# A change to a kernel

A Trainium2 kernel in Tile for eight cores. Each change is traced through the code before it is run; then its result is given, and at the end why.

## The inputs

From the reference program:

~~~python
D_MODEL = 2048
BATCH = 1
SEQ = 256
DEPTH = 1
CHUNK = 64
WINDOW = 128
WINDOW_CHUNKS = WINDOW // CHUNK
ATTN_WIDTH = D_MODEL // 2
ATTN_HEAD_DIM = 64
ATTN_HEADS = ATTN_WIDTH // ATTN_HEAD_DIM
ATTN_KV_HEADS = max(1, ATTN_HEADS // 8)
ATTN_KV_WIDTH = ATTN_KV_HEADS * ATTN_HEAD_DIM
RET_WIDTH = D_MODEL - ATTN_WIDTH
RET_HEADS = 4
RET_HEAD_DIM = RET_WIDTH // RET_HEADS
D_MIX = ATTN_WIDTH + RET_WIDTH
D_FF = ((8 * D_MODEL // 3 + 255) // 256) * 256
ROPE_BASE = 10000.0
EPS = 1e-6
IN_SPLITS = (ATTN_WIDTH, ATTN_KV_WIDTH, ATTN_KV_WIDTH, RET_WIDTH, RET_WIDTH, RET_WIDTH, RET_WIDTH)
D_IN = sum(IN_SPLITS)
kernel_name = 'hybrid_swa_sink_retention_macaron'
_drawn_inputs = setup_float32
def setup_float32(seed: int = 0) -> dict:
    key = jax.random.key(0)
    ks = jax.random.split(key, 16)
    def normal(k, shape, scale):
        return jax.random.normal(k, shape, jnp.float32) * scale
    return {
        'x': normal(ks[0], (BATCH, SEQ, D_MODEL), 1.0),
        'norm_ffn1_w': 1.0 + normal(ks[1], (DEPTH, D_MODEL), 0.02),
        'ffn1_w_gate': normal(ks[2], (DEPTH, D_MODEL, D_FF), D_MODEL ** -0.5),
        'ffn1_w_up': normal(ks[3], (DEPTH, D_MODEL, D_FF), D_MODEL ** -0.5),
        'ffn1_w_down': normal(ks[4], (DEPTH, D_FF, D_MODEL), D_FF ** -0.5),
        'norm_mix_w': 1.0 + normal(ks[5], (DEPTH, D_MODEL), 0.02),
        'w_in': normal(ks[6], (DEPTH, D_MODEL, D_IN), D_MODEL ** -0.5),
        'attn_sinks': normal(ks[7], (DEPTH, ATTN_HEADS), 1.0),
        'ret_gn_w': 1.0 + normal(ks[8], (DEPTH, RET_WIDTH), 0.02),
        'w_out': normal(ks[9], (DEPTH, D_MIX, D_MODEL), D_MIX ** -0.5),
        'norm_ffn2_w': 1.0 + normal(ks[10], (DEPTH, D_MODEL), 0.02),
        'ffn2_w_gate': normal(ks[11], (DEPTH, D_MODEL, D_FF), D_MODEL ** -0.5),
        'ffn2_w_up': normal(ks[12], (DEPTH, D_MODEL, D_FF), D_MODEL ** -0.5),
        'ffn2_w_down': normal(ks[13], (DEPTH, D_FF, D_MODEL), D_FF ** -0.5),
        'norm_final_w': 1.0 + normal(ks[14], (D_MODEL,), 0.02),
    }
def setup_float32(seed=0):
    import zlib
    import numpy as np
    out = dict(_drawn_inputs(seed))
    spreads = {}
    factors = {'norm_ffn1_w': 5.322,
     'norm_mix_w': 3.399,
     'attn_sinks': 171.817,
     'ret_gn_w': 64.432,
     'norm_ffn2_w': 32.869,
     'norm_final_w': 21.64}
    for name, (base, spread) in spreads.items():
        noise = np.random.default_rng([zlib.crc32(name.encode()), seed]).standard_normal(out[name].shape)
        drawn = base * np.exp(spread * noise) if base else spread * noise
        out[name] = __import__('jax').numpy.asarray(drawn.astype(out[name].dtype))
    for name, factor in factors.items():
        out[name] = (out[name] * factor).astype(out[name].dtype)
    return out
def setup_inputs():
    return {k: jnp.asarray(v).astype(jnp.bfloat16) for k, v in setup_float32(0).items()}
~~~

## The kernel

This version passes the check below.

~~~python
import numpy as np
import ml_dtypes
import concourse.bass as bass
import concourse.tile as tile
from concourse import mybir
from contextlib import ExitStack
BF = mybir.dt.bfloat16
F32 = mybir.dt.float32
ACTF = mybir.ActivationFunctionType
ALU = mybir.AluOpType
AX = mybir.AxisListType
ET = mybir.EngineType
GRP = [list(range(8))]
D = 2048
KT = 16
EPS = 1e-6
def input_shard_spec():
    c8 = ("core_a", "core_b", "hbm")
    return {
        "ffn1_w_gate": (None, None, c8),
        "ffn1_w_up": (None, None, c8),
        "ffn1_w_down": (None, c8, None),
        "ffn2_w_gate": (None, None, c8),
        "ffn2_w_up": (None, None, c8),
        "ffn2_w_down": (None, c8, None),
    }
def _tables():
    s = np.arange(256, dtype=np.float64)
    inv = 10000.0 ** (-np.arange(0, 256, 2, dtype=np.float64) / 256.0)
    ang = inv[:, None] * s[None, :]
    trig = np.stack([np.cos(ang), np.sin(ang)], axis=1).astype(np.float32)
    gam = 1.0 - 2.0 ** (-5.0 - np.arange(4, dtype=np.float64))
    m = np.arange(128)[:, None]
    n = np.arange(128)[None, :]
    dec = np.zeros((4, 128, 2, 128), np.float32)
    for h in range(4):
        dec[h, :, 0, :] = np.where(n >= m, gam[h] ** np.maximum(n - m, 0), 0.0) / 16.0
        dec[h, :, 1, :] = gam[h] ** (n + 128 - m) / 16.0
    i = np.arange(128)
    ident = np.eye(128, dtype=np.float32)
    same_p = (i[:, None] % 16 == i[None, :] % 16).astype(np.float32)
    sel = np.zeros((128, 2, 32), np.float32)
    for a in range(2):
        sel[:, a, :] = (i[:, None] % 16 + a * 16 == np.arange(32)[None, :])
    e8 = np.zeros((128, 2, 128), np.float32)
    e8[:8, 0] = (i[None, :] // 16 == np.arange(8)[:, None])
    e8[:8, 1] = (i[None, :] % 8 == np.arange(8)[:, None])
    small = np.concatenate([ident, sel.reshape(128, 64), e8.reshape(128, 256)], axis=1).astype(ml_dtypes.bfloat16)
    perm = (i[:, None] == (i[None, :] % 8) * 16 + i[None, :] // 8)
    same_q = (i[:, None] // 8 == i[None, :] // 8)
    sel16 = (i[:, None] % 16 == np.arange(16)[None, :])
    identf = np.eye(128)
    sums = np.concatenate([same_p, same_q, 2.0 * perm, identf, sel16], axis=1).astype(np.float32)
    return trig.reshape(128, 512), dec.reshape(4, 128, 256), sums, small
def kernel(tc, ins, outs):
    nc = tc.nc
    trig_np, dec_np, samep_np, small_np = _tables()
    trig_d = nc.inline_tensor(trig_np, name="trig_tab")
    dec_d = nc.inline_tensor(dec_np, name="dec_tab")
    samep_d = nc.inline_tensor(samep_np, name="samep_tab")
    small_d = nc.inline_tensor(small_np, name="small_tab")
    pid = nc.partition_id()
    with ExitStack() as es:
        cst = es.enter_context(tc.tile_pool(name="cst", bufs=1))
        wp = es.enter_context(tc.tile_pool(name="wp", bufs=1))
        act = es.enter_context(tc.tile_pool(name="act", bufs=1))
        wk = es.enter_context(tc.tile_pool(name="wk", bufs=3))
        ps = es.enter_context(tc.tile_pool(name="ps", bufs=1, space=bass.MemoryType.PSUM))
        NB = {"gu": 5, "dn": 2, "ex": 1}
        def bank(tag, dtype=F32, shape=(128, 512), name=None):
            return ps.tile(list(shape), dtype, name=name or tag, tag=tag, bufs=NB[tag])
        es.enter_context(tc.manual_schedule(engines={ET.PE, ET.DVE, ET.Activation, ET.Pool, ET.SP}))
        paced = []
        def wload(out, in_, pace=0, after=None):
            i = nc.sync.dma_start(out=out, in_=in_)
            if after is None and pace and len(paced) >= pace:
                after = paced[-pace]
            if after is not None:
                tc.add_manual_dep(i.ins, after.ins.name,
                                  mybir.DependencyInfo(mybir.DependencyClass.Sync, mybir.DependencyReason.DATA),
                                  reason="bounded weight queue")
            paced.append(i)
            return i
        x = ins["x"][0]
        small = cst.tile([128, 448], BF, name="small")
        xin = [wk.tile([128, D], BF, name=f"xin{h}", tag="big4", bufs=5) for h in range(2)]
        nw3s = {0: cst.tile([16, 128], BF, name="nw3"), 16: cst.tile([32, 128], BF, name="nw2")}
        nc.sync.dma_start(out=xin[0][:, 0:1024], in_=x[0:128, 0:1024])
        nc.scalar.dma_start(out=small[:], in_=small_d[:, :])
        nc.scalar.dma_start(out=nw3s[0][:], in_=ins["norm_ffn1_w"].rearrange("o (k p) -> (o k) p", p=128))
        nc.sync.dma_start(out=xin[0][:, 1024:2048], in_=x[0:128, 1024:2048])
        ident = small[:, 0:128]
        sel = small[:, 128:192].rearrange("p (a c) -> p a c", a=2)
        e8 = [small[0:8, 192:320], small[0:8, 320:448]]
        def gu_weights(pref, pace, hook=None):
            g = ins[pref + "_w_gate"][0].rearrange("(k p) c -> p k c", p=128)
            u = ins[pref + "_w_up"][0].rearrange("(k p) c -> p k c", p=128)
            slabs = []
            for s in range(8):
                t = wp.tile([128, 2, 2, 704], BF, name=f"wgu{s}", tag=f"wgu{s}")
                p = pace + 1 if pace and s >= 4 else pace
                wload(t[:, :, 0, :], g[:, 2 * s:2 * s + 2, :], p)
                wload(t[:, :, 1, :], u[:, 2 * s:2 * s + 2, :], p)
                slabs.append(t)
                if hook is not None:
                    hook(s)
            return slabs
        def dn_weights(pref, pace):
            dn = ins[pref + "_w_down"][0]
            wd = []
            wdt = wp.tile([128, 2, 512], BF, name="wdt", tag="wdt")
            for q in range(4):
                t = wp.tile([128, 5, 512], BF, name=f"wd{q}", tag=f"wd{q}")
                src = dn[0:640, q * 512:(q + 1) * 512].rearrange("(t p) c -> p t c", p=128)
                if pace:
                    wload(t[:, 0:3, :], src[:, 0:3, :], pace)
                    wload(t[:, 3:5, :], src[:, 3:5, :], pace)
                else:
                    wload(t[:], src, pace)
                wd.append(t)
                if q == 0:
                    for b in range(2):
                        wload(wdt[b * 64:b * 64 + 64, :, :], dn[640:704, :].rearrange("p (a b c) -> p a b c", b=2, c=512)[:, :, b, :], pace)
            return wd, wdt
        def hook1(s):
            if s == 0:
                for c in (0, 1024):
                    nc.sync.dma_start(out=xin[1][:, c:c + 1024], in_=x[128:256, c:c + 1024])
            if s == 1:
                for j, nm in enumerate(("norm_mix_w", "norm_ffn2_w")):
                    nc.sync.dma_start(out=nw3s[16][j * 16:16 + j * 16, :], in_=ins[nm].rearrange("o (k p) -> (o k) p", p=128))
        S1 = gu_weights("ffn1", 0, hook1)
        samep = cst.tile([128, 528], F32, name="samep")
        nc.sync.dma_start(out=samep[:], in_=samep_d[:, :])
        identf, sel16 = samep[:, 384:512], samep[:, 512:528]
        nws = cst.tile([8, 256], BF, name="nws")
        nc.sync.dma_start(out=nws[:], in_=ins["norm_final_w"].rearrange("(g c) -> g c", c=256))
        hd = pid // 2
        kv = pid // 4
        wd1, wdt1 = dn_weights("ffn1", 0)
        trig = cst.tile([128, 2, 256], F32, name="trig")
        nc.sync.dma_start(out=trig[:], in_=trig_d[:, :].rearrange("p (a s) -> p a s", a=2))
        dec = cst.tile([128, 2, 128], F32, name="dec")
        nc.sync.dma_start(out=dec[:], in_=dec_d[bass.ds(hd, 1), :, :].rearrange("o p (a s) -> (o p) a s", a=2))
        gnw = cst.tile([128, 128], BF, name="gnw")
        nc.sync.dma_start(out=gnw[:], in_=ins["ret_gn_w"][0, bass.ds(pid * 128, 128)].partition_broadcast(128))
        snk = cst.tile([128, 2], BF, name="snk")
        nc.sync.dma_start(out=snk[:], in_=ins["attn_sinks"][0, bass.ds(pid * 2, 2)].partition_broadcast(128))
        xo = [cst.tile([128, 256], BF, name=f"xo{h}") for h in range(2)]
        for h in range(2):
            nc.sync.dma_start(out=xo[h][:], in_=x[bass.ds(pid * 16 + h * 128, 16), :].rearrange("p (g c) -> g p c", c=256))
        win = wp.tile([128, KT, 1088], BF, name="win")
        wi = ins["w_in"][0].rearrange("(k p) c -> p k c", p=128)
        segs = [(128, 1280 + hd * 256, 256), (384, 2304 + hd * 256, 256), (768, 3328 + pid * 128, 128),
                (0, pid * 128, 128), (640, 1024 + kv * 64, 64), (896, 1152 + kv * 64, 64),
                (960, 4352 + pid * 128, 128)]
        for lo, src, n in segs:
            step = 4 if n > 64 else 8
            for kk in range(0, KT, step):
                wload(win[:, kk:kk + step, lo:lo + n], wi[:, kk:kk + step, bass.ds(src, n)], 4)
        wout = wp.tile([128, 2, D], BF, name="wout")
        for j in range(2):
            for c in range(0, D, 1024):
                wload(wout[:, j, c:c + 1024], ins["w_out"][0, bass.ds(pid * 128 + j * 1024, 128), c:c + 1024], 3)
        g2 = ins["ffn2_w_gate"][0].rearrange("(k p) c -> p k c", p=128)
        u2 = ins["ffn2_w_up"][0].rearrange("(k p) c -> p k c", p=128)
        S2 = []
        def load2(s, a, after=None):
            if a == 0:
                S2.append(wp.tile([128, 2, 2, 704], BF, name=f"wgu{s}", tag=f"wgu{s}"))
            wload(S2[s][:, :, a, :], (g2, u2)[a][:, 2 * s:2 * s + 2, :], 3, after)
        for i in range(3):
            load2(i // 2, i % 2)
        zer = cst.tile([128, 128], BF, name="zer")
        nc.vector.memset(zer[:], 0.0)
        ones = cst.tile([128, 128], F32, name="ones")
        nc.vector.memset(ones[:], 1.0)
        eighth = cst.tile([128, 128], F32, name="eighth")
        nc.vector.memset(eighth[:], 0.125)
        mhalf = cst.tile([128, 16], F32, name="mhalf")
        nc.vector.memset(mhalf[:], -0.5)
        onesb = cst.tile([128, 128], BF, name="onesb")
        nc.gpsimd.memset(onesb[:], 1.0)
        qind = cst.tile([128, 128], BF, name="qind")
        kmask = cst.tile([128, 128], BF, name="kmask")
        nc.gpsimd.memset(qind[:], 0.0)
        nc.gpsimd.memset(kmask[:], 0.0)
        nc.gpsimd.memset(qind[:, 0:64], 1.0)
        nc.gpsimd.memset(kmask[:, 64:128], -1e30)
        selq = cst.tile([128, 8, 128], BF, name="selq")
        nc.gpsimd.memset(selq[:], 0.0)
        for g in range(8):
            nc.gpsimd.tensor_copy(selq[:, g, g::8], small[:, 128:144])
        def rsqrt(out, v):
            nc.gpsimd.tensor_tensor(out=out, in0=v, in1=mhalf[:, 0:v.shape[1]], op=ALU.pow)
        rs_buf = [act.tile([128, D], BF, name=f"rs{h}") for h in range(2)]
        ag_buf = [act.tile([128, 8, 16, KT], BF, name=f"ag{h}") for h in range(2)]
        st_buf = [act.tile([128, 8, 6], F32, name=f"st{h}") for h in range(2)]
        rb_buf = [act.tile([128, 8, 16], F32, name=f"rb{h}") for h in range(2)]
        rf_buf = act.tile([128, 8], F32, name="rf")
        shared = [t[:] for t in rs_buf + ag_buf + st_buf + rb_buf + [rf_buf]]
        cc = es.enter_context(tc.collective(replica_groups=GRP, shared_outs=shared, sems=28))
        sems = list(cc.sems)
        def gather(dst, src, pattern, kind):
            sem = sems.pop()
            n = cc.remote_dma_broadcast_einops(dst, src, remote_sem=sem, **{kind: pattern})
            cc.wait_inc(sem, n, acquire=[dst])
        mm = nc.tensor.matmul
        aw = cst.tile([128, 1], F32, name="aw")
        nc.scalar.activation(aw[:], mhalf[:, 0:1], ACTF.Square)
        warm = bank("ex")
        for i in range(18):
            mm(warm[:, 0:128], lhsT=zer[:], rhs=zer[:], start=True, stop=True)
        w1t = cst.tile([128, 16], F32, name="w1t")
        w2t = cst.tile([128, 32], F32, name="w2t")
        def norm_cols(dst, a, b, tag="ex"):
            pnw = bank(tag, BF, (128, b - a), "pnw")
            nc.tensor.transpose(pnw[:], nw3s[a][:], ident[0:b - a, 0:b - a])
            nc.vector.tensor_copy(dst[:], pnw[:])
        warm = bank("ex")
        hT1 = [wk.tile([128, KT, 128], BF, name=f"hT1{h}", tag="big4", bufs=5) for h in range(2)]
        rbc = [cst.tile([128, 128], F32, name=f"rbc{h}") for h in range(2)]
        ssq = cst.tile([128, 2], F32, name="ssq1")
        def xpose_t(h, k4, tag):
            pt = bank(tag, BF, (128, 4, 128), "pt")
            for j in range(4):
                k = k4 * 4 + j
                nc.tensor.transpose(pt[:, j, :], xin[h][:, k * 128:(k + 1) * 128], ident)
            return pt
        def xpose_e(h, k4, pt):
            if k4 != 2:
                nc.vector.tensor_tensor(out=hT1[h][:, k4 * 4:k4 * 4 + 4, :], in0=pt[:],
                                        in1=w1t[:, k4 * 4:k4 * 4 + 4].unsqueeze(2).to_broadcast([128, 4, 128]), op=ALU.mult)
            else:
                for j in range(4):
                    k = k4 * 4 + j
                    nc.scalar.activation(hT1[h][:, k, :], pt[:, j, :], ACTF.Copy, scale=w1t[:, k:k + 1])
        def rms1_sq(h):
            junk = wk.tile([128, D], BF, name="junk", tag="big4", bufs=5)
            nc.scalar.activation(junk[:], xin[h][:], ACTF.Square, accum_out=ssq[:, h:h + 1])
        def rms1(h):
            v = wk.tile([128, 1], F32, name="v1")
            nc.vector.tensor_scalar(v[:], ssq[:, h:h + 1], 1.0 / D, EPS, ALU.mult, ALU.add)
            r = wk.tile([128, 1], F32, name="r1")
            rsqrt(r[:], v[:])
            dg = wk.tile([128, 128], F32, name="dg", tag="dg", bufs=2)
            nc.vector.tensor_scalar_mul(dg[:], ident, r[:])
            return dg
        def rms1_mm(h, dg):
            pr = bank("ex")
            mm(pr[:, 0:128], lhsT=ones[:], rhs=dg[:], start=True, stop=True)
            nc.scalar.copy(rbc[h][:], pr[:, 0:128])
        nwb = cst.tile([128, 2, 256], F32, name="nwb")
        def norm_w():
            pw = bank("ex")
            for j in range(2):
                mm(pw[:, j * 256:j * 256 + 256], lhsT=e8[j], rhs=nws[:], start=True, stop=True)
            nc.scalar.copy(nwb[:].rearrange("p j c -> p (j c)"), pw[:])
        def tail_copy(slabs, wgt, s):
            nc.vector.tensor_copy(wgt[:, 2 * s:2 * s + 2, :].rearrange("p k (a c) -> p k a c", a=2), slabs[s][:, :, :, 640:704])
        def pair_mm(pt, slabs, rhs, b, k, st, sp):
            t = slabs[k // 2]
            n = 2 if b < 2 else 1
            for j in range(n):
                c = (2 * b + j) * 128
                for gu in range(2):
                    o = (2 * j + gu) * 128
                    mm(pt[:, o:o + 128], lhsT=t[:, k % 2, gu, c:c + 128], rhs=rhs(k),
                       start=st and j == 0 and gu == 0, stop=sp and j == n - 1 and gu == 1)
        def tail_mm(pt, wgt, rhs, k, sp):
            mm(pt[:, 256:384], lhsT=wgt[:, k, :], rhs=rhs(k), start=False, stop=sp)
        def ev_scale(pt, b, rb):
            w = 512 if b < 2 else 384
            sc = wk.tile([128, 4, 128], F32, name="sc", tag="m1", bufs=3)
            nc.vector.tensor_tensor(out=sc[:, 0:w // 128, :], in0=pt[:, 0:w].rearrange("p (a t) -> p a t", t=128),
                                    in1=rb[:].unsqueeze(1).to_broadcast([128, w // 128, 128]), op=ALU.mult)
            return sc[:].rearrange("p a t -> p (a t)")
        def ev_silu(src, b):
            n = 2 if b < 2 else 1
            sg = wk.tile([128, 2, 128], F32, name="sg", tag="sg", bufs=3)
            v = src[:, 0:n * 256].rearrange("p (j g t) -> p j g t", g=2, t=128)
            nc.scalar.activation(sg[:, 0:n, :], v[:, :, 0, :], ACTF.Silu)
            r = [sg, v, None, None]
            if b == 2:
                s5 = wk.tile([64, 128], F32, name="s5", tag="s5", bufs=1)
                u5 = wk.tile([64, 128], F32, name="u5", tag="u5", bufs=1)
                nc.scalar.activation(s5[:], src[0:64, 256:384], ACTF.Silu)
                nc.scalar.copy(u5[:], src[64:128, 256:384])
                r[2:] = [s5, u5]
            return r
        def ev_mul(hid, b, r):
            n = 2 if b < 2 else 1
            sg, v, s5, u5 = r
            nc.vector.tensor_tensor(out=hid[:, 2 * b:2 * b + n, :], in0=sg[:, 0:n, :], in1=v[:, :, 1, :], op=ALU.mult)
            if b == 2:
                nc.vector.tensor_tensor(out=hid[0:64, 5, :], in0=s5[:], in1=u5[:], op=ALU.mult)
                nc.vector.tensor_tensor(out=hid[64:128, 5, :], in0=s5[:], in1=u5[:], op=ALU.mult)
        def gu_evac(pts, hid, bs, rb):
            pend = []
            for pt, b in zip(pts, bs):
                src = ev_scale(pt, b, rb) if rb is not None else pt[:]
                pend.append((b, ev_silu(src, b)))
                if len(pend) > 1:
                    ev_mul(hid, *pend.pop(0))
            for t in pend:
                ev_mul(hid, *t)
        class Down:
            def __init__(self, hid, wd, wdt, tags=("dn", "dn")):
                self.hid, self.wd, self.wdt, self.tags = hid, wd, wdt, tags
                self.send = wk.tile([128, D], BF, name="send", tag="big4", bufs=5)
                self.p = {}
            def main(self, q, t0, t1):
                if t0 == 0:
                    self.p[q] = bank(self.tags[q // 2])
                for t in range(t0, t1):
                    mm(self.p[q][:], lhsT=self.hid[:, t, :], rhs=self.wd[q][:, t, :], start=t == 0, stop=False)
            def tails(self, pair):
                for b in range(2):
                    q = pair * 2 + b
                    mm(self.p[q][:], lhsT=self.hid[b * 64:b * 64 + 64, 5, :], rhs=self.wdt[b * 64:b * 64 + 64, pair, :], start=False, stop=True)
                for b in range(2):
                    q = pair * 2 + b
                    o = self.send[:, q * 512:(q + 1) * 512]
                    if b == 0:
                        nc.vector.tensor_copy(o, self.p[q][:])
                    else:
                        nc.scalar.copy(o, self.p[q][:])
            def last_main(self, q):
                b = q % 2
                p = [bank(t) for t in ("ex", "dn")] if b else [bank("gu"), bank("gu")]
                for t in range(5):
                    for a in range(2):
                        mm(p[a][:, 0:256], lhsT=self.hid[:, t, :], rhs=self.wd[q][:, t, a * 256:a * 256 + 256], start=t == 0, stop=False)
                for a in range(2):
                    mm(p[a][:, 0:256], lhsT=self.hid[b * 64:b * 64 + 64, 5, :], rhs=self.wdt[b * 64:b * 64 + 64, 1, a * 256:a * 256 + 256], start=False, stop=True)
                o = q * 512
                nc.vector.tensor_copy(self.send[:, o:o + 256], p[0][:, 0:256])
                nc.scalar.copy(self.send[:, o + 256:o + 512], p[1][:, 0:256])
            def pair(self, pair):
                for b in range(2):
                    self.main(pair * 2 + b, 0, 5)
                self.tails(pair)
        xres = [xo[0], xo[1]]
        class Exch:
            def __init__(self, l, h, scale):
                self.l, self.h, self.scale = l, h, scale
                self.tag = "ex" if l == 0 and h == 0 else "dn"
            def send(self, snd, part, n=1024):
                a = part * n
                gather(rs_buf[self.h][:, a:a + n], snd[:, a:a + n], "R (S p) f -> S (R p) f", "rearrange")
            def resid_q(self):
                self.p = bank("gu")
                mm(self.p[:, 0:256], lhsT=samep[:, 256:384], rhs=xres[self.h][:], start=True, stop=False)
            def select_q(self, gs):
                for g in gs:
                    mm(self.p[:, 0:256], lhsT=selq[:, g, :], rhs=rs_buf[self.h][:, g * 256:(g + 1) * 256], start=False, stop=g == 7)
            def select(self, part):
                if part == 0:
                    self.p = bank("ex")
                for a in range(2):
                    for j in (2 * part, 2 * part + 1):
                        g = 2 * j + a
                        mm(self.p[32 * j:32 * j + 32, 0:256], lhsT=sel[:, a, :], rhs=rs_buf[self.h][:, g * 256:(g + 1) * 256],
                           start=a == 0, stop=a == 1)
                if part == 1:
                    self.resid()
            def resid(self):
                self.xn = xn = act.tile([128, 256], F32, name=f"xn{self.l}{self.h}", tag=f"xn{self.h}", bufs=2)
                nc.vector.scalar_tensor_tensor(out=xn[:], in0=self.p[:, 0:256], scalar=self.scale, in1=xres[self.h][:], op0=ALU.mult, op1=ALU.add)
                xres[self.h] = xn
                sq = wk.tile([128, 256], BF, name="sq", tag="sq", bufs=1)
                self.s = wk.tile([128, 1], F32, name="s")
                nc.scalar.activation(sq[:], xn[:], ACTF.Square, accum_out=self.s[:])
            def trans(self):
                p = bank("ex", F32, (128, 2, 128), "ptr")
                for j in range(2):
                    nc.tensor.transpose(p[:, j, :], self.xn[:, j * 128:(j + 1) * 128], identf)
                ho = wk.tile([128, 16, 8, 2], BF, name="ho", tag="ho", bufs=2)
                w = w2t[:, 16 * self.l:16 * self.l + 16].rearrange("p (g j) -> p j g", j=2)
                self.ho_i = nc.vector.tensor_tensor(out=ho[:].rearrange("p t g j -> p j g t"), in0=p[:].rearrange("p j (g t) -> p j g t", t=16),
                                                    in1=w.unsqueeze(3).to_broadcast([128, 2, 8, 16]), op=ALU.mult)
                gather(ag_buf[self.h][:].rearrange("p r t k -> p r (t k)"), ho[:].rearrange("p t g j -> p (t g j)"), "R p f -> S p R f", "repeat")
            def stats(self):
                p2 = bank(self.tag)
                mm(p2[:, 0:1], lhsT=samep[:, 0:128], rhs=self.s[:], start=True, stop=True)
                v = wk.tile([128, 1], F32, name="v")
                nc.vector.tensor_scalar(v[:], p2[:, 0:1], 1.0 / D, EPS, ALU.mult, ALU.add)
                r = wk.tile([128, 1], F32, name="r")
                rsqrt(r[:], v[:])
                self.ss = wk.tile([128, 16], F32, name="ss")
                nc.gpsimd.tensor_tensor(out=self.ss[:], in0=sel16, in1=r[:].to_broadcast([128, 16]), op=ALU.mult)
            def spread(self):
                p3 = bank(self.tag)
                mm(p3[:, 0:16], lhsT=eighth[:], rhs=self.ss[:], start=True, stop=True)
                r16 = wk.tile([128, 16], F32, name="r16")
                nc.scalar.copy(r16[:], p3[:, 0:16])
                gather(rb_buf[self.h][:], r16[:], "R p f -> S p R f", "repeat")
            def fstats(self):
                p2 = bank("ex")
                mm(p2[:, 0:1], lhsT=samep[:, self.h * 128:(self.h + 1) * 128], rhs=self.s[:], start=True, stop=True)
                v = wk.tile([128, 1], F32, name="v")
                nc.vector.tensor_scalar(v[:], p2[:, 0:1], 1.0 / D, EPS, ALU.mult, ALU.add)
                self.r = wk.tile([128, 1], F32, name="r")
                rsqrt(self.r[:], v[:])
            def finish_a(self):
                hn = wk.tile([128, 256], BF, name="hn", tag="hn", bufs=1)
                nc.vector.scalar_tensor_tensor(out=hn[:], in0=self.xn[:], scalar=self.r[:], in1=nwb[:, 0, :], op0=ALU.mult, op1=ALU.mult)
                gather(ag_buf[0][:].rearrange("p r t k -> p r (t k)"), hn[:], "R p f -> S p R f", "repeat")
            def store_a(self):
                for g in range(8):
                    nc.sync.dma_start(
                        out=outs[0][0, 0:128, g * 256:(g + 1) * 256].rearrange("(r p) c -> p r c", p=16),
                        in_=ag_buf[0][g * 16:(g + 1) * 16, :, :, :].rearrange("p r t k -> p r (t k)"))
            def finish_b(self):
                hn = wk.tile([128, 256], BF, name="hn", tag="hn", bufs=1)
                sq = wk.tile([128, 256], BF, name="sq", tag="sq", bufs=1)
                self.s = wk.tile([128, 1], F32, name="s")
                nc.vector.scalar_tensor_tensor(out=hn[:], in0=self.p[:, 0:256], scalar=0.5, in1=nwb[:, 1, :], op0=ALU.mult, op1=ALU.mult)
                nc.scalar.activation(sq[:], self.p[:, 0:256], ACTF.Square, scale=0.5, accum_out=self.s[:])
                gather(ag_buf[1][:].rearrange("p r t k -> p r (t k)"), hn[:], "R p f -> S p R f", "repeat")
                self.fstats()
                gather(rf_buf[:], self.r[:], "R p f -> S p (R f)", "repeat")
            def store_b(self):
                yo = wk.tile([128, 8, 256], BF, name="yo", tag="big4", bufs=5)
                for r in range(8):
                    src = ag_buf[1][:, r, :, :].rearrange("p t k -> p (t k)")
                    if r in (2, 5):
                        nc.scalar.activation(yo[:, r, :], src, ACTF.Copy, scale=rf_buf[:, r:r + 1])
                    else:
                        nc.vector.tensor_scalar_mul(yo[:, r, :], src, rf_buf[:, r:r + 1])
                    if r in (1, 4, 7):
                        r0 = r - 2 if r > 1 else 0
                        nc.sync.dma_start(
                            out=outs[0][0, 128 + r0 * 16:128 + (r + 1) * 16, :].rearrange("(r p) (g c) -> (p g) r c", p=16, c=256),
                            in_=yo[:, r0:r + 1, :])
        def hrhs(h):
            v = ag_buf[h][:].rearrange("p r t k -> p (r t) k")
            return lambda k: v[:, :, k]
        rhs1 = [lambda k, h=h: hT1[h][:, k, :] for h in range(2)]
        wgt1 = wp.tile([128, KT, 128], BF, name="wgt", tag="wgt")
        pts = [xpose_t(0, k4, "dn" if k4 < 2 else "gu") for k4 in range(4)]
        for i in range(8):
            mm(warm[:, 0:128], lhsT=zer[:], rhs=zer[:], start=True, stop=True)
        norm_cols(w1t, 0, 16)
        for k4 in range(4):
            xpose_e(0, k4, pts[k4])
        warm = bank("ex")
        for i in range(16):
            mm(warm[:, 0:128], lhsT=zer[:], rhs=zer[:], start=True, stop=True)
        pA = [bank("gu") for _ in range(3)]
        pB = None
        hidA = wk.tile([128, 6, 128], BF, name="hid", tag="hid", bufs=2)
        hidB = wk.tile([128, 6, 128], BF, name="hid", tag="hid", bufs=2)
        kb = 0
        def b01(k):
            for b in range(2):
                pair_mm(pB[b], S1, rhs1[1], b, k, k == 0, k == KT - 1)
        nfill = (2, 1, 2, 1, 2, 1, 1, 1)
        for s in range(8):
            if s >= 1:
                tail_copy(S1, wgt1, s - 1)
            for k in (2 * s, 2 * s + 1):
                for b in range(3):
                    pair_mm(pA[b], S1, rhs1[0], b, k, k == 0, False if b == 2 else k == KT - 1)
            if s == 0:
                for k4 in range(3):
                    xpose_e(1, k4, xpose_t(1, k4, "dn" if k4 < 2 else "ex"))
                pB = [bank("gu") for _ in range(2)]
            if s >= 1:
                for k in (2 * s - 2, 2 * s - 1):
                    tail_mm(pA[2], wgt1, rhs1[0], k, False)
            if s == 2:
                dgA = rms1(0)
                rms1_sq(1)
            if s == 4:
                rms1_mm(0, dgA)
                dgB = rms1(1)
            if s == 6:
                rms1_mm(1, dgB)
                norm_cols(w2t, 16, 48, "dn")
            for _ in range(nfill[s]):
                b01(kb)
                kb += 1
            if s == 0:
                xpose_e(1, 3, xpose_t(1, 3, "dn"))
                rms1_sq(0)
        tail_copy(S1, wgt1, 7)
        b01(kb)
        kb += 1
        for k in (14, 15):
            tail_mm(pA[2], wgt1, rhs1[0], k, k == 15)
        gu_evac(pA, hidA, range(3), rbc[0])
        while kb < KT:
            b01(kb)
            kb += 1
        gu_evac(pB, hidB, range(2), rbc[1])
        dA = Down(hidA, wd1, wdt1)
        eA, eB = Exch(0, 0, 0.5), Exch(0, 1, 0.5)
        dA.pair(0)
        eA.send(dA.send, 0)
        pB2 = bank("gu")
        def b2(k):
            pair_mm(pB2, S1, rhs1[1], 2, k, k == 0, False)
            tail_mm(pB2, wgt1, rhs1[1], k, k == KT - 1)
        for k in range(0, 6):
            b2(k)
        dA.pair(1)
        eA.send(dA.send, 1)
        for k in range(6, KT):
            b2(k)
        gu_evac([pB2], hidB, [2], rbc[1])
        dB = Down(hidB, wd1, wdt1, ("dn", "gu"))
        dB.main(0, 0, 4)
        eA.select(0)
        dB.main(1, 0, 4)
        eA.select(1)
        dB.main(2, 0, 2)
        eA.trans()
        dB.main(2, 2, 4)
        dB.main(0, 4, 5)
        dB.main(1, 4, 5)
        dB.tails(0)
        eB.send(dB.send, 0)
        eA.stats()
        dB.main(3, 0, 4)
        dB.main(2, 4, 5)
        dB.main(3, 4, 5)
        eA.spread()
        dB.tails(1)
        eB.send(dB.send, 1)
        hm = [hrhs(0), hrhs(1)]
        rbv = [rb_buf[h][:].rearrange("p r t -> p (r t)") for h in range(2)]
        kc = act.tile([128, 256], BF, name="kc")
        vr = act.tile([128, 64], BF, name="vr")
        snk8 = cst.tile([128, 2], BF, name="snk8")
        class Mix:
            def __init__(self, h):
                self.h, self.nb = h, h + 1
            def rqk(self, j, k0=0, k1=KT):
                h = self.h
                if j == 0 and k0 == 0:
                    self.pb = bank("gu")
                c = 128 + 128 * j
                for k in range(k0, k1):
                    mm(self.pb[:, j * 128:(j + 1) * 128], lhsT=win[:, k, c:c + 128], rhs=hm[h](k), start=k == 0, stop=k == KT - 1)
            def tgs(self):
                h = self.h
                self.tg = tg = wk.tile([128, 2, 128], F32, name="tg", tag="tg", bufs=2)
                nc.vector.tensor_tensor(out=tg[:], in0=trig[:, :, h * 128:(h + 1) * 128], in1=rbv[h].unsqueeze(1).to_broadcast([128, 2, 128]), op=ALU.mult)
            def rot1(self):
                h = self.h
                rot = self.rot = act.tile([128, 4, 128], BF, name=f"rot{h}")
                self.m1 = m1 = wk.tile([128, 4, 128], F32, name="m1", tag="m1", bufs=3)
                self.m2 = m2 = wk.tile([128, 4, 128], F32, name="m2", tag="m2", bufs=2)
                pbv = self.pb[:].rearrange("p (a t) -> p a t", t=128)
                tg = self.tg
                cs = tg[:, 0, :].unsqueeze(1).to_broadcast([128, 4, 128])
                sn = tg[:, 1, :].unsqueeze(1).to_broadcast([128, 4, 128])
                nc.vector.tensor_tensor(out=m1[:], in0=pbv, in1=cs, op=ALU.mult)
                self.pbv, self.sn = pbv, sn
            def rot2(self):
                m1, m2, rot = self.m1, self.m2, self.rot
                nc.vector.tensor_tensor(out=m2[:], in0=self.pbv, in1=self.sn, op=ALU.mult)
            def rot3(self):
                m1, m2, rot = self.m1, self.m2, self.rot
                nc.vector.tensor_tensor(out=rot[:, 0::2, :], in0=m1[:, 0::2, :], in1=m2[:, 1::2, :], op=ALU.subtract)
                nc.vector.tensor_tensor(out=rot[:, 1::2, :], in0=m2[:, 0::2, :], in1=m1[:, 1::2, :], op=ALU.add)
            def rcol(self):
                h = self.h
                prc = bank("dn")
                mm(prc[:, 0:1], lhsT=rbv[h][0:1, :], rhs=ones[0:1, 0:1], start=True, stop=True)
                self.rc = rc = wk.tile([128, 2], F32, name="rc")
                nc.vector.tensor_copy(rc[:, 0:1], prc[:, 0:1])
                nc.vector.tensor_scalar_mul(rc[:, 1:2], prc[:, 0:1], 0.5)
            def vgr(self, k0=0, k1=KT):
                h = self.h
                if k0 == 0:
                    self.pc = bank("gu")
                for k in range(k0, k1):
                    mm(self.pc[:, 0:128], lhsT=hm[h](k), rhs=win[:, k, 768:896], start=k == 0, stop=k == KT - 1)
            def vr_evac(self):
                h = self.h
                self.vt = act.tile([128, 128], BF, name=f"vt{h}")
                nc.scalar.activation(self.vt[:], self.pc[:, 0:128], ACTF.Copy, scale=self.rc[:, 0:1])
            def vga(self):
                h = self.h
                self.pg = bank("gu")
                for k in range(KT):
                    mm(self.pg[:, 0:64], lhsT=hm[h](k), rhs=win[:, k, 896:960], start=k == 0, stop=k == KT - 1)
            def va_evac(self):
                h = self.h
                self.va = act.tile([128, 64], BF, name=f"va{h}")
                nc.scalar.activation(self.va[:], self.pg[:, 0:64], ACTF.Copy, scale=self.rc[:, 0:1])
                src = self.va[64:128, :] if h == 0 else self.va[0:64, :]
                nc.gpsimd.tensor_copy(vr[h * 64:h * 64 + 64, :], src)
            def vgg(self, k0=0, k1=KT):
                h = self.h
                if k0 == 0:
                    self.pg = bank("gu")
                for k in range(k0, k1):
                    mm(self.pg[:, 64:192], lhsT=hm[h](k), rhs=win[:, k, 960:1088], start=k == 0, stop=k == KT - 1)
            def vgg_evac(self):
                h, pg, rc = self.h, self.pg, self.rc
                th = wk.tile([128, 128], F32, name="th", tag="th", bufs=1)
                nc.scalar.activation(th[:], pg[:, 64:192], ACTF.Tanh, scale=rc[:, 1:2])
                sl = wk.tile([128, 128], F32, name="sl", tag="sl", bufs=1)
                nc.vector.scalar_tensor_tensor(out=sl[:], in0=th[:], scalar=1.0, in1=pg[:, 64:192], op0=ALU.add, op1=ALU.mult)
                self.gg = act.tile([128, 128], F32, name=f"gg{h}")
                nc.vector.scalar_tensor_tensor(out=self.gg[:], in0=sl[:], scalar=rc[:, 1:2], in1=gnw[:], op0=ALU.mult, op1=ALU.mult)
            def qk0(self):
                h = self.h
                pa = self.pa = bank("gu")
                for k in range(KT):
                    mm(pa[:, 0:128], lhsT=win[:, k, 0:128], rhs=hm[h](k), start=k == 0, stop=k == KT - 1)
            def qk1(self):
                h, pa = self.h, self.pa
                for k in range(KT):
                    mm(pa[:, 128:256], lhsT=win[:, k, 640:768], rhs=hm[h](k), start=k == 0, stop=k == KT - 1)
                self.qT = act.tile([128, 128], BF, name=f"qT{h}")
                nc.vector.tensor_tensor(out=self.qT[:], in0=pa[:, 0:128], in1=rbv[h], op=ALU.mult)
                nc.vector.tensor_tensor(out=kc[:, h * 128:(h + 1) * 128], in0=pa[:, 128:256], in1=rbv[h], op=ALU.mult)
            def ret_s(self):
                h, nb = self.h, self.nb
                pS = bank("gu")
                self.blocks = [(h, 0)] if h == 0 else [(1, 0), (0, 1)]
                for i, (kh, db) in enumerate(self.blocks):
                    for j in range(2):
                        mm(pS[:, i * 128:(i + 1) * 128], lhsT=M[kh].rot[:, 2 + j, :], rhs=self.rot[:, j, :], start=j == 0, stop=j == 1)
                self.pT = act.tile([128, 2, 128], BF, name=f"pT{h}")
                nc.vector.tensor_tensor(out=self.pT[:, 0:nb, :], in0=pS[:, 0:nb * 128].rearrange("p (a t) -> p a t", t=128), in1=dec[:, 0:nb, :], op=ALU.mult)
            def ret_o(self):
                h, nb = self.h, self.nb
                pR = bank("gu")
                for i, (kh, db) in enumerate(self.blocks):
                    mm(pR[:, 0:128], lhsT=self.pT[:, i, :], rhs=M[kh].vt[:], start=i == 0, stop=i == nb - 1)
                stt = act.tile([128, 6], F32, name=f"stt{h}")
                if True:
                    nc.vector.bn_stats(stt[:], pR[:, 0:128])
                    gather(st_buf[h][:], stt[:], "R p f -> S p R f", "repeat")
                self.ro = act.tile([128, 128], F32, name=f"ro{h}")
                nc.scalar.copy(self.ro[:], pR[:, 0:128])
            def logits(self):
                h = self.h
                self.pL = [bank("gu"), bank("gu")]
                for hh in range(2):
                    pr = slice(hh * 64, hh * 64 + 64)
                    p1 = slice(hh * 64, hh * 64 + 1)
                    pL = self.pL[hh]
                    if h == 0:
                        mm(pL[:, 0:128], lhsT=self.qT[pr, :], rhs=kc[pr, 0:128], start=True, stop=False)
                        mm(pL[:, 0:128], lhsT=qind[p1, :], rhs=kmask[p1, :], start=False, stop=False)
                    else:
                        for c in range(2):
                            mm(pL[c * 64:c * 64 + 64, 0:128], lhsT=self.qT[pr, c * 64:c * 64 + 64], rhs=kc[pr, 64 + c * 64:192 + c * 64], start=True, stop=False)
                    mm(pL[:, 128:129], lhsT=onesb[p1, :], rhs=snk8[p1, hh:hh + 1], start=False, stop=True)
            def sm1(self):
                mx = wk.tile([128, 2], F32, name="mx")
                for hh in range(2):
                    nc.vector.tensor_reduce(out=mx[:, hh:hh + 1], in_=self.pL[hh][:, 0:129], axis=AX.X, op=ALU.max)
                nm = wk.tile([128, 2], F32, name="nm")
                nc.vector.tensor_scalar_mul(nm[:], mx[:], -0.125)
                self.pe = wk.tile([128, 2, 132], F32, name="pe", tag="pe", bufs=2)
                self.sm = wk.tile([128, 2], F32, name="sm")
                for hh in range(2):
                    nc.scalar.activation(self.pe[:, hh, 0:129], self.pL[hh][:, 0:129], ACTF.Exp, bias=nm[:, hh:hh + 1], scale=0.125, accum_out=self.sm[:, hh:hh + 1])
            def sm2(self):
                rd = wk.tile([128, 2], F32, name="rd")
                nc.vector.reciprocal(rd[:], self.sm[:])
                self.pn = wk.tile([128, 2, 128], BF, name="pn", tag="pn", bufs=2)
                for hh in range(2):
                    nc.vector.tensor_scalar_mul(self.pn[:, hh, :], self.pe[:, hh, 0:128], rd[:, hh:hh + 1])
            def att_x(self):
                pX = bank("gu", BF, (128, 2, 128), "pX")
                for hh in range(2):
                    nc.tensor.transpose(pX[:, hh, :], self.pn[:, hh, :], ident)
                self.pXs = wk.tile([128, 2, 128], BF, name="pXs", tag="pXs", bufs=2)
                nc.vector.tensor_copy(self.pXs[:], pX[:])
            def att_o(self):
                pO = bank("gu")
                for hh in range(2):
                    o = pO[hh * 64:(hh + 1) * 64, :]
                    if self.h == 0:
                        mm(o[:, 0:128], lhsT=self.va[:], rhs=self.pXs[:, hh, :], start=True, stop=True)
                    else:
                        mm(o[:, 0:64], lhsT=vr[:], rhs=self.pXs[:, hh, 0:64], start=True, stop=True)
                        mm(o[:, 64:128], lhsT=self.va[:], rhs=self.pXs[:, hh, 64:128], start=True, stop=True)
                self.ao = act.tile([128, 128], BF, name=f"ao{self.h}")
                nc.scalar.copy(self.ao[:], pO[:, 0:128])
            def gn1(self):
                h = self.h
                self.mv = mv = wk.tile([128, 2], F32, name="mv")
                nc.vector.bn_aggr(mv[:], st_buf[h][:, bass.ds(hd * 2, 2), :].rearrange("p a b -> p (a b)"))
                ve = wk.tile([128, 1], F32, name="ve")
                nc.vector.tensor_scalar(ve[:], mv[:, 1:2], EPS, None, ALU.add)
                self.rg = wk.tile([128, 1], F32, name="rg")
                rsqrt(self.rg[:], ve[:])
            def gn2(self):
                mv, rg = self.mv, self.rg
                cn = wk.tile([128, 128], F32, name="cn", tag="cn", bufs=1)
                nc.vector.tensor_scalar(cn[:], self.ro[:], mv[:, 0:1], rg[:], ALU.subtract, ALU.mult)
                self.rt = wk.tile([128, 128], BF, name="rt", tag="rt", bufs=2)
                nc.vector.tensor_tensor(out=self.rt[:], in0=cn[:], in1=self.gg[:], op=ALU.mult)
            def ret_t(self):
                pY = bank("gu", BF, (128, 128), "pY")
                nc.tensor.transpose(pY[:], self.rt[:], ident)
                self.rT = act.tile([128, 128], BF, name=f"rT{self.h}")
                nc.scalar.copy(self.rT[:], pY[:])
            def outproj(self, e):
                send = wk.tile([128, D], BF, name="send", tag="big4", bufs=5)
                p = [bank("dn"), bank("dn"), bank("gu"), bank("gu")]
                for q in range(4):
                    mm(p[q][:], lhsT=self.ao[:], rhs=wout[:, 0, q * 512:(q + 1) * 512], start=True, stop=False)
                    mm(p[q][:], lhsT=self.rT[:], rhs=wout[:, 1, q * 512:(q + 1) * 512], start=False, stop=True)
                    if q % 2 == 0:
                        nc.vector.tensor_copy(send[:, q * 512:(q + 1) * 512], p[q][:])
                    else:
                        self.out_i = nc.scalar.copy(send[:, q * 512:(q + 1) * 512], p[q][:])
                        e.send(send, q // 2)
        nc.vector.tensor_scalar_mul(snk8[:], snk[:], 8.0)
        M = [Mix(0), Mix(1)]
        A, B = M
        fA, fB = Exch(1, 0, 1.0), Exch(1, 1, 1.0)
        nc.scalar.activation(aw[:], mhalf[:, 0:1], ACTF.Exp)
        A.rqk(0)
        A.rqk(1)
        eB.select(0)
        A.rqk(2)
        A.tgs()
        A.rqk(3)
        A.rot1()
        A.vgr()
        eB.select(1)
        A.rot2()
        for kk in range(0, KT, 8):
            nc.scalar.copy(win[:, kk:kk + 8, 704:768], win[:, kk:kk + 8, 640:704])
        A.rcol()
        A.qk0()
        eB.trans()
        A.rot3()
        A.vr_evac()
        A.qk1()
        eB.stats()
        A.ret_s()
        A.vga()
        A.va_evac()
        A.logits()
        A.sm1()
        A.ret_o()
        A.vgg()
        A.sm2()
        eB.spread()
        A.vgg_evac()
        B.rqk(0)
        A.att_x()
        A.gn1()
        A.gn2()
        B.rqk(1)
        A.att_o()
        A.ret_t()
        B.rqk(2, 0, 6)
        B.tgs()
        B.rcol()
        A.outproj(fA)
        load2(1, 1, A.out_i)
        B.rqk(2, 6, KT)
        B.rqk(3)
        B.rot1()
        B.rot2()
        fA.select(0)
        B.vgr()
        fA.select(1)
        B.rot3()
        B.vr_evac()
        B.vga()
        B.va_evac()
        fA.trans()
        for i in range(4, 16):
            load2(i // 2, i % 2, fA.ho_i if i == 4 else None)
        wd2, wdt2 = dn_weights("ffn2", 3)
        B.ret_s()
        B.qk0()
        B.qk1()
        B.ret_o()
        B.logits()
        fA.stats()
        B.vgg()
        B.sm1()
        B.vgg_evac()
        B.sm2()
        B.gn1()
        B.gn2()
        wgt2 = wp.tile([128, KT, 128], BF, name="wgt", tag="wgt")
        rhs2 = [hrhs(0), hrhs(1)]
        gA, gB = Exch(2, 0, 0.5), Exch(2, 1, 0.5)
        hid2 = [wk.tile([128, 6, 128], BF, name="hid", tag="hid", bufs=2) for _ in range(2)]
        pA = [bank("gu") for _ in range(3)]
        for s in range(8):
            if s == 1:
                fA.spread()
                B.att_x()
                B.ret_t()
            if s == 2:
                B.att_o()
            if s == 3:
                B.outproj(fB)
            for k in (2 * s, 2 * s + 1):
                for b in range(3):
                    pair_mm(pA[b], S2, rhs2[0], b, k, k == 0, False if b == 2 else k == KT - 1)
            if s >= 1:
                tail_copy(S2, wgt2, s - 1)
                for k in (2 * s - 2, 2 * s - 1):
                    tail_mm(pA[2], wgt2, rhs2[0], k, False)
            if s == 5:
                fB.select(0)
                fB.select(1)
            if s == 6:
                fB.trans()
                fB.stats()
            if s == 7:
                fB.spread()
        tail_copy(S2, wgt2, 7)
        for k in (14, 15):
            tail_mm(pA[2], wgt2, rhs2[0], k, k == 15)
        gu_evac(pA, hid2[0], range(3), rbv[0])
        def gu_bank(h, b):
            pt = bank("gu")
            for k in range(KT):
                pair_mm(pt, S2, rhs2[h], b, k, k == 0, k == KT - 1 and b < 2)
                if b == 2:
                    tail_mm(pt, wgt2, rhs2[h], k, k == KT - 1)
            gu_evac([pt], hid2[h], [b], rbv[h])
        dA2 = Down(hid2[0], wd2, wdt2)
        gu_bank(1, 0)
        dA2.pair(0)
        gA.send(dA2.send, 0)
        norm_w()
        gu_bank(1, 1)
        dA2.pair(1)
        gA.send(dA2.send, 1)
        pB2 = bank("gu")
        for k in range(KT):
            pair_mm(pB2, S2, rhs2[1], 2, k, k == 0, False)
            tail_mm(pB2, wgt2, rhs2[1], k, k == KT - 1)
            if k == 6:
                gA.select(0)
            if k == 9:
                gA.select(1)
            if k == 13:
                gA.fstats()
        gA.finish_a()
        gu_evac([pB2], hid2[1], [2], rbv[1])
        gA.store_a()
        dB2 = Down(hid2[1], wd2, wdt2, ("dn", "gu"))
        dB2.main(0, 0, 4)
        dB2.main(1, 0, 4)
        gB.resid_q()
        dB2.main(0, 4, 5)
        dB2.main(1, 4, 5)
        dB2.tails(0)
        gB.send(dB2.send, 0)
        for q in (2, 3):
            dB2.last_main(q)
            gB.send(dB2.send, q, 512)
        gB.select_q(range(0, 4))
        gB.select_q((4, 5))
        gB.select_q((6, 7))
        gB.finish_b()
        gB.store_b()
~~~

## The check

Each version is built for the chip and then run in the instruction-level simulator with its race detector on. The run must end, and the outputs must be finite and agree with the reference within bounds. A version can fail by a data race, a semaphore race, a deadlock, NaN or inf, wrong values, a read of memory that it has not written, or a refusal by the build. The simulator fills memory that was never written with NaN and refuses most reads of bytes that still belong to an earlier tile. Tile gives a tile its slot at its first write; tiles of one tag take their slots in the order in which the code first writes them, while other ready work may be reordered; a deadlock over slots is found when the kernel is built.

## Change 1, to the kernel above

~~~diff
--- before.py
+++ after.py
@@ -169,7 +169,7 @@
             if a == 0:
                 S2.append(wp.tile([128, 2, 2, 704], BF, name=f"wgu{s}", tag=f"wgu{s}"))
             wload(S2[s][:, :, a, :], (g2, u2)[a][:, 2 * s:2 * s + 2, :], 3, after)
-        for i in range(3):
+        for i in range(4):
             load2(i // 2, i % 2)
         zer = cst.tile([128, 128], BF, name="zer")
         nc.vector.memset(zer[:], 0.0)
@@ -705,11 +705,14 @@
                 nc.tensor.transpose(pY[:], self.rt[:], ident)
                 self.rT = act.tile([128, 128], BF, name=f"rT{self.h}")
                 nc.scalar.copy(self.rT[:], pY[:])
+            def out_ao(self):
+                self.po = [bank("dn"), bank("dn"), bank("gu"), bank("gu")]
+                for q in range(4):
+                    mm(self.po[q][:], lhsT=self.ao[:], rhs=wout[:, 0, q * 512:(q + 1) * 512], start=True, stop=False)
             def outproj(self, e):
                 send = wk.tile([128, D], BF, name="send", tag="big4", bufs=5)
-                p = [bank("dn"), bank("dn"), bank("gu"), bank("gu")]
+                p = self.po
                 for q in range(4):
-                    mm(p[q][:], lhsT=self.ao[:], rhs=wout[:, 0, q * 512:(q + 1) * 512], start=True, stop=False)
                     mm(p[q][:], lhsT=self.rT[:], rhs=wout[:, 1, q * 512:(q + 1) * 512], start=False, stop=True)
                     if q % 2 == 0:
                         nc.vector.tensor_copy(send[:, q * 512:(q + 1) * 512], p[q][:])
@@ -754,29 +757,44 @@
         A.att_x()
         A.gn1()
         A.gn2()
-        B.rqk(1)
+        B.rqk(1, 0, 8)
         A.att_o()
+        B.rqk(1, 8, KT)
+        B.rcol()
+        A.out_ao()
         A.ret_t()
+        B.tgs()
         B.rqk(2, 0, 6)
-        B.tgs()
-        B.rcol()
         A.outproj(fA)
-        load2(1, 1, A.out_i)
+        for i in (4, 5):
+            load2(i // 2, i % 2, A.out_i if i == 4 else None)
         B.rqk(2, 6, KT)
         B.rqk(3)
         B.rot1()
         B.rot2()
         fA.select(0)
-        B.vgr()
+        B.vgr(0, 10)
         fA.select(1)
+        B.vgr(10, KT)
+        fA.trans()
         B.rot3()
         B.vr_evac()
+        for i in range(6, 16):
+            load2(i // 2, i % 2, fA.ho_i if i == 6 else None)
+        wd2, wdt2 = [], wp.tile([128, 2, 512], BF, name="wdt", tag="wdt")
+        def load_wd2(q, after=None):
+            dn = ins["ffn2_w_down"][0]
+            t = wp.tile([128, 5, 512], BF, name=f"wd{q}", tag=f"wd{q}")
+            src = dn[0:640, q * 512:(q + 1) * 512].rearrange("(t p) c -> p t c", p=128)
+            wload(t[:, 0:3, :], src[:, 0:3, :], 3, after)
+            wload(t[:, 3:5, :], src[:, 3:5, :], 3)
+            wd2.append(t)
+            if q == 0:
+                for b in range(2):
+                    wload(wdt2[b * 64:b * 64 + 64, :, :], dn[640:704, :].rearrange("p (a b c) -> p a b c", b=2, c=512)[:, :, b, :], 3)
+        load_wd2(0)
         B.vga()
         B.va_evac()
-        fA.trans()
-        for i in range(4, 16):
-            load2(i // 2, i % 2, fA.ho_i if i == 4 else None)
-        wd2, wdt2 = dn_weights("ffn2", 3)
         B.ret_s()
         B.qk0()
         B.qk1()
@@ -797,11 +815,13 @@
         for s in range(8):
             if s == 1:
                 fA.spread()
+            if s == 2:
                 B.att_x()
+            if s == 3:
                 B.ret_t()
-            if s == 2:
                 B.att_o()
-            if s == 3:
+            if s == 4:
+                B.out_ao()
                 B.outproj(fB)
             for k in (2 * s, 2 * s + 1):
                 for b in range(3):
@@ -810,17 +830,18 @@
                 tail_copy(S2, wgt2, s - 1)
                 for k in (2 * s - 2, 2 * s - 1):
                     tail_mm(pA[2], wgt2, rhs2[0], k, False)
-            if s == 5:
+            if s == 6:
                 fB.select(0)
                 fB.select(1)
-            if s == 6:
+            if s == 7:
                 fB.trans()
                 fB.stats()
-            if s == 7:
-                fB.spread()
+                for q in range(1, 4):
+                    load_wd2(q, fB.ho_i if q == 1 else None)
         tail_copy(S2, wgt2, 7)
         for k in (14, 15):
             tail_mm(pA[2], wgt2, rhs2[0], k, k == 15)
+        fB.spread()
         gu_evac(pA, hid2[0], range(3), rbv[0])
         def gu_bank(h, b):
             pt = bank("gu")
~~~

### Trace

1. The diff, hunk by hunk.
 - `range(3)` becomes `range(4)`: `load2(1, 1)` is issued early, into the second half of tag `wgu1`.
 - `outproj` is split. `out_ao` takes two `dn` and two `gu` banks and does the `start=True` halves; `outproj` adds the `rT` halves.
 - Middle of the mix: `B.rqk(1)` is cut at k=8, `B.rcol` and `A.out_ao` move before `A.ret_t`, and `B.tgs` moves before `B.rqk(2, 0, 6)`. Loads 4 and 5 follow `A.out_i`. `B.vgr` is cut at 10, `fA.trans` moves before `B.rot3`, loads 6 to 15 move up, and `load_wd2(0)` replaces the whole `dn_weights("ffn2", 3)`.
 - Slab loop: `att_x` goes to s=2, `ret_t` and `att_o` to s=3, `out_ao` with `outproj` to s=4, `fB.select` to s=6, and `fB.trans`, `fB.stats` and `load_wd2(1..3)` to s=7. `fB.spread` moves after the loop.

2. Early load. `S2[1]` is created at i=2 (`a == 0`), and i=3 writes `[:, :, 1, :]` of the same tile. The old occupant is `S1[1]`, last read by `b2(3)` and `tail_copy`, none of which needs an SP transfer that stands behind this one. Its pacing is `paced[-3]`, an earlier DMA. The list of loads is now 0-3, 4-5, 6-15: each index once, and `a == 0` (even i) always precedes its odd partner, so `S2` is filled in order. Closed.

3. Do the split groups survive? For q=0..3, `out_ao` writes `po[q][:]` with `start=True, stop=False`, and `outproj` writes the same 512 columns with `start=False, stop=True`. Between them PE runs `ret_t` in its own `gu` bank and `rqk(2, 0, 6)` in `B.pb`. The Trainium skill says a first matmul clears written-bits only in its own 2 KiB bank on the quadrants it writes, so the bits of `po` stay set and the second half adds. Matmuls finish in program order. The sums are the same as before.

4. Can `gu` run out around `A.out_ao`? Five slots. `B.pb` is held from `B.rqk(0)` to `rot2`. `pX` is freed by the `pXs` copy, `pO` by the `ao` copy. `out_ao` takes two, giving three; `ret_t` takes `pY`, giving four. The fifth is spare. A strict rotation would matter, but the old order also put its 15th allocation on the slot of the 10th (`B.pb`) while that was held; since that build passed, slots come from the free ones. `B.vgr` takes `pc` after `rot1` and `rot2`, with `po` already evacuated. No shortage.

5. Can `dn` block? Two slots. `B.rcol` takes one and both its DVE reads are queued before any copy of `outproj`. `out_ao` needs both slots, so PE waits for those DVE reads, and DVE stands behind `gn1`, which waits for the `st` gather sent in `A.ret_o`, earlier on PE on every core. The `prc` matmul needs `rb_buf[1]`, sent by `eB.spread` before `B.rqk(0)`. Nothing there needs a later PE instruction. In the loop, `dn` is used by `fA.spread` at s=1, `out_ao` at s=4, `fB.stats` at s=7 and `fB.spread` after, each with its evacuation queued. No cycle.

6. `B.rqk` pieces. `rqk(1, 0, 8)` starts at k=0 and `rqk(1, 8, KT)` stops at 15; `pb` is allocated only for `j == 0 and k0 == 0`, so columns 128-255 are one group. `vgr(0, 10)` allocates `pc`, `vgr(10, KT)` does not. `fA.select(1)` between them writes the `ex` bank. `att_o` between the `rqk` halves has its own bank. Complete.

7. Names and producers. `self.po` is set by `out_ao` before both `outproj` calls. `A.ao` is written in `att_o`, before `A.out_ao`; at s=3 `B.att_o` writes `B.ao` before s=4, and `B.rT` also comes at s=3. `B.tg` is written before `rot1`; `rc` before `vr_evac`. `m1` and `m2` written in `rot1`/`rot2` wait for the later `rot3` with no other use of those tags between. All are defined.

8. Does the earlier `fA.trans` overwrite `ag_buf[0]` under a reader? Readers through `hm[0]` are `A.rqk`, `vgr`, `qk0`, `qk1`, `vga`, `vgg`, all on PE before `A.outproj`. A peer sends its `ho` only after its `fA.select`, which needs this core's `fA` data, copied from banks whose matmuls follow those reads. The order is thus carried by the `rs` exchange. The `ex` bank of `trans` waits for `resid` to read `self.p`; that DVE instruction precedes the `ho` product. Closed by that exchange.

9. The same for `fB`. `fB.trans` rewrites `ag_buf[1]`; its B readers end with `B.vgg`, before `B.outproj(fB)`. `fB.spread` rewrites `rb_buf[1]`, read by `B.tgs`, `B.rcol` and `B.qk1`, also earlier. Its new readers, `gu_evac` with `rbv[1]`, come in `gu_bank(1, 0)`, after `fB.spread` with its acquiring wait. `rhs2[1]` is likewise first read there. Right data.

10. Semaphores: `sems.pop()` runs once per gather, and the number of gathers is unchanged. All cores trace one program, so a moved pop, as of `fA.trans` and others, names the same semaphore everywhere. No semaphore is reused by it.

11. Loop banks. `pA` holds three `gu`; two are left. At s=2 `pX`, at s=3 `pY` and `pO`, at s=4 two `po`. `pO` needs `pX` or a free one; `po` needs `pY` and `pO` evacuated, both by Activation copies issued at s=3 with inputs from PE already issued. `outproj` evacuates at s=4. PE waits, but the awaited copies stand behind nothing from s=4 on.

12. Down weights. `wd2` is filled as 0 at the middle, 1..3 at s=7; `dA2` reads `self.wd[q]` later. The slices 0:3 and 3:5 cover all five slabs, and `wdt2` gets both partition halves at q=0, the same expressions as `dn_weights`. Could SP lock up on `fB.ho_i`? Loads 4-15 stand before it, so the loop's slabs arrive; `fB.ho` needs PE, DVE and the peers only. The stores come after. `fB.ho_i` is set by `fB.trans` in the same branch, just before. The old `wd1` tiles were last read in `dB.tails(1)`. Closed.

13. Space: every tile keeps its tag and shape and no tag is added, so nothing grows. New operands are the old instructions moved, so engine rules are unaffected.

14. Weighing: no fault was met. The riskiest new access is the pair of `gu` and pair of `dn` banks held open over `ret_t` and `rqk(2, 0, 6)`, closed by four live `gu` slots of five and by `B.rcol` standing before `A.out_ao`. The forecast is a pass.

Verdict before the run: it passes the check (chance of passing: 88 in 100).

### Result

The version passed the check.

## Why change 1 passed

A near version deadlocked:

~~~text
concourse.bass_interp.DeadlockException: Deadlock detected!
Tile dn_1232 (needed by I-1233, InstMatmult from kernel.py::571) is waiting for a slot of tag 'dn' (without tag= or offset=, a tile's tag is its name) of pool 'ps' (bufs=2); all of that tag's slots are held by dn_1220, dn_1221.
If the tiles on a line above must be live at the same time, raise bufs= for their tag or give some of them another tag.
Core 0, ins I-1235, InstTensorCopy from kernel.py::573 deadlocked waiting for instruction I-1233, InstMatmult from kernel.py::571 to complete in instruction I-1235
[cut]
~~~

From that version to this one:

~~~diff
--- before.py
+++ after.py
@@ -761,7 +761,7 @@
         A.att_o()
         B.rqk(1, 8, KT)
+        B.rcol()
         A.out_ao()
         A.ret_t()
-        B.rcol()
         B.tgs()
         B.rqk(2, 0, 6)
~~~

The tag `dn` has two slots (`"dn": 2`). `A.out_ao` takes both with `bank("dn"), bank("dn")`, writes each with `start=True, stop=False`, and leaves them open. They fall free only after the `rT` matmuls and the copies to `send` in `A.outproj`.

Any `dn` tile first written between those two calls therefore needs a third slot. `rcol` asks for one with `prc = bank("dn")`. In this version `B.rcol()` stands before `A.out_ao()`. Its two DVE reads of `prc` do not depend on `outproj`, so its slot is returned and both banks can be taken.

The near version put `B.rcol()` after `A.out_ao()` and `A.ret_t()`. Its message says that `dn_1232`, needed by matmult I-1233, waits while `dn_1220` and `dn_1221` hold the tag. These are `prc` and the two `dn` banks of `self.po`: counted back from line 705 of the diff, the `pY` transpose, line 571 is the `mm` of `rcol`. I-1235, a TensorCopy from line 573 waiting for I-1233, is the copy to `rc`. PE reaches `A.outproj` only after the `rcol` matmul, so the holders cannot be freed.

In the kernel before the change, `outproj` opened and closed its banks in one call, after `B.rcol()`. The rule, that two slots cannot serve three live tiles, comes from the code and the message.

On a chip. No chip run of this version is shown, and a pass in the simulator leaves that open.

The trace in hindsight. The forecast was right. Step 5 decided it, finding that `out_ao` "needs both slots" and that the `rcol` reads are queued before any copy of `outproj`; step 14 named the order.

Step 12 is false where it says "The old `wd1` tiles were last read in `dB.tails(1)`": `tails` reads `wdt1`, and the last read of a `wd1` tile is `dB.main(3, 4, 5)`. Both precede the new loads. The same step says that `fB.ho` "needs PE, DVE and the peers only", which leaves out Activation: its copies in `B.outproj` fill half of `send`. They wait for no SP load that stands behind `fB.ho_i`, so the conclusion holds.

Step 4's count recounts correctly: from `A.rqk(0)`, `B.pb` is the 10th `gu` tile and the old `outproj` takes the 14th and 15th. Its conclusion that slots come from the free ones was an inference about the builder. The pass shows that the `gu` banks suffice in this order.

To carry over. When an accumulation is split so that its PSUM banks stay open across other calls, list every tile of the same tag first written between opening and evacuation, and compare the live count with `bufs`. Here one two-slot tag was filled, so `rcol` could not stand between `out_ao` and `outproj`.
